# A change to a kernel

A Trainium2 kernel in raw Bass. Each change is traced through the code before it is run; then its result is given, and at the end why.

## The inputs

From the reference program:

~~~python
D_MODEL = 1024
BATCH = 1
SEQ = 512
DEPTH = 2
GRID_W = 64
CTX_LEN = 256
N_MIXERS = 3
DN_ALPHA = (2 * DEPTH) ** 0.25
DN_BETA = (8 * DEPTH) ** -0.25
LN_EPS = 1e-5
RK_HEAD = 64
RK_HEADS = D_MODEL // RK_HEAD
RK_DECAY_LORA = 64
RK_ICLR_LORA = 64
RK_GATE_LORA = 128
RK_DECAY_SCALE = math.exp(-0.5)
RK_GN_EPS = 64e-5
POOL_WINDOWS = (2, 4, 8, 16)
POOL_GROUP = D_MODEL // len(POOL_WINDOWS)
GDN_HEAD = 128
GDN_HEADS = D_MODEL // GDN_HEAD
GDN_CONV = 4
GDN_CHUNK = 64
GDN_NORM_EPS = 1e-6
GDN_IN = 4 * D_MODEL + 4 * GDN_HEADS
D_FF = 2816
N_EXPERTS = 8
TOP_K = 2
D_FF_EXPERT = 1408
N_RWKV_LAYERS = len(range(0, DEPTH, N_MIXERS))
N_POOL_LAYERS = len(range(1, DEPTH, N_MIXERS))
N_GDN_LAYERS = len(range(2, DEPTH, N_MIXERS))
N_DENSE_LAYERS = len(range(0, DEPTH, 2))
N_MOE_LAYERS = len(range(1, DEPTH, 2))
DEPTH_2 = 1
HEAD_DIM = 64
MIX_WIDTH = D_MODEL
WIDTH_A = MIX_WIDTH // 2
WIDTH_B = MIX_WIDTH - WIDTH_A
N_HEADS_A = WIDTH_A // HEAD_DIM
CONV_WIDTH = 3
def setup_inputs(seed=0):
    out = dict(first_inputs(seed))
    for name, value in second_inputs(seed + 1).items():
        if name != "x":
            out[name + "_2"] = value
    return out
def setup_inputs(seed=0):
    import zlib
    import numpy as np
    out = dict(_drawn_inputs(seed))
    spreads = {}
    factors = {'ctx': 5.675,
     'c_ctx': 5.844,
     'rk_w1': 3.408,
     'rk_w2': 3.507,
     'rk_k_k': 6.218,
     'rk_lnx_g': 3.09,
     'rk_lnx_b': 8.0,
     'moe_router_b': 5.662,
     'norm1_g_2': 3.198,
     'q_norm_a_2': 8.0,
     'k_norm_a_2': 8.0,
     'q_norm_b_2': 8.0,
     'k_norm_b_2': 8.0,
     'lambda_q1_2': 3.799,
     'lambda_k1_2': 3.555,
     'lambda_q2_2': 4.277,
     'lambda_k2_2': 3.64,
     'conv_b_2': 5.056}
    for name, (base, spread) in spreads.items():
        noise = np.random.default_rng([zlib.crc32(name.encode()), seed]).standard_normal(out[name].shape)
        drawn = base * np.exp(spread * noise) if base else spread * noise
        out[name] = jnp.asarray(drawn.astype(out[name].dtype))
    for name, factor in factors.items():
        out[name] = (out[name] * factor).astype(out[name].dtype)
    return out
~~~

## The kernel

This version passes the check below. Parts that the changes do not touch are left out, as marked.

~~~python
from contextlib import ExitStack
import numpy as np
from concourse import mybir
from concourse.bass import AP, IndirectOffsetOnAxis, ds
F32 = mybir.dt.float32
I32 = mybir.dt.int32
F32R = mybir.dt.float32r
ALU = mybir.AluOpType
ACT = mybir.ActivationFunctionType
AX = mybir.AxisListType.X
P = 128
D = 1024
KT = D // P
SEQ = 512
# ... lines 15 to 24 left out
ITEMS = 2 * SEQ // P + NE - 1
# ... lines 26 to 33 left out
GRID_W = 64
# ... lines 35 to 38 left out
SLOT = FT * P
WINDOWS = (2, 4, 8, 16)
PADW = 8
# ... lines 42 to 44 left out
for _name, _n in (("c", 24), ("cc", 24), ("adab", 144), ("lng", 32), ("lnb", 32), ("mu", 48), ("pair", 72),
                  ("pscale", 8), ("n1g", 8), ("n2g", 8), ("qna", 1), ("kna", 1), ("qnb", 1), ("knb", 1),
# ... lines 47 to 72 left out
class Ring:
    def __init__(self, nc, ctx):
        with nc.sbuf_tensor("w_ring_parts", [P, SLOTS * SLOT], F32R) as self.parts:
            pass
        self.all = ctx.enter_context(nc.sbuf_tensor("w_ring", [P, SLOTS * SLOT], F32))
        self.buf = [self.all[:, s * SLOT:(s + 1) * SLOT] for s in range(SLOTS)]
        self.loaded = [ctx.enter_context(nc.semaphore(f"w_loaded{s}")) for s in range(SLOTS)]
        self.used = [ctx.enter_context(nc.semaphore(f"w_used{s}")) for s in range(SLOTS)]
        self.drained = [ctx.enter_context(nc.semaphore(f"ps_drained{s}")) for s in range(SLOTS)]
        self.rounded = [ctx.enter_context(nc.semaphore(f"w_rounded{s}")) for s in range(SLOTS)]
        self.split = [ctx.enter_context(nc.semaphore(f"w_split{s}")) for s in range(SLOTS)]
# ... lines 84 to 95 left out
class Split:
    def __init__(self, nc, ctx, ring, name, width):
        self.nc, self.ring, self.width = nc, ring, width
        hi, lo = (ctx.enter_context(nc.sbuf_tensor(f"sb_{q}_{name}", [P, SLOTS, width], F32R)) for q in ("hi", "lo"))
# ... lines 100 to 131 left out
class Stream:
    EARLY, HALF = 9, FT // 2
    def __init__(self, kernel, ctx, name, up=FT):
        self.nc, self.ring, self.name, self.UP = kernel.nc, kernel.ring, name, up
        self.hi, self.lo = ([ctx.enter_context(self.nc.sbuf_tensor(f"sb_{q}_{name}{i}", [P, 2 * KT * P], F32R)) for i in range(2)]
# ... lines 137 to 145 left out
    def leading(self, act, item):
        n, at, width = self.where(item)
        before = item - 2
        if 0 <= before:
            if before >= self.UP and (before - self.UP) % 2 == 0:
                act.wait_ge(self.half, (before - self.UP) // 2 + 1)
            else:
                self.chunk_used(act, self.where(before)[0])
# ... lines 154 to 199 left out
class Entry:
    def __init__(self, kernel, ctx, name, src, own, gamma, beta, layer, scale, shift, SQ, R, H, HH=None, HL=None):
        self.k, self.nc, self.src, self.own, self.SQ, self.R, self.H, self.HH, self.HL = kernel, kernel.nc, src, own, SQ, R, H, HH, HL
# ... lines 203 to 209 left out
        self.act_m = kernel.marks(name + "_act", [f"q{k}" for k in self.squares] + ["root"] + [f"h{k}" for k in range(1, KT, 2)] * (HH is not None)
                                  + [f"x{k}" for k in range(KT)] * (center and HH is not None))
        self.dve_m = kernel.marks(name + "_dve", (["s01", "s23", "s03"] + [f"c{k}" for k in range(KT)] if center else
                                                  ["q7", "q6", "s67", "q5", "s57"]) + ["by"] + ["scaled"] * center + ["plus", "rec"]
                                  + [x for k in range(KT + 2) for x in [f"n{k}"] * (k < KT) + [f"h{k - 2}"] * (k >= 2 and k % 2 == 0)]
                                   * (HH is not None))
# ... lines 216 to 237 left out
    def scalar_sums(self, act, weights):
        S, dve_m, act_m = self.nc.scalar, self.dve_m, self.act_m
# ... lines 240 to 245 left out
        S.activation(self.R[:, :], self.k.ps[:, 7, :], ACT.Sqrt,
                     bias=self.k.tiny[:, 0:1] if self.center else self.k.tiny[:, 2:3]).then_inc(*act_m.did("root"))
        act.wait_ge(dve_m.sem, dve_m.at("plus"))
    def scalar(self, act, weights):
        S, dve_m, act_m = self.nc.scalar, self.dve_m, self.act_m
        self.scalar_sums(act, weights)
        for k in range(KT):
            act.wait_ge(dve_m.sem, dve_m.at(f"n{k}"))
            S.activation(self.HH[:, k, :], self.own[:, k, :], ACT.Identity, bias=self.cols[:, 1, k:k + 1],
                         scale=self.cols[:, 0, k:k + 1]).then_inc(self.k.s_hi, 1)
            if k % 2:
                S.activation(self.H[:, k, :], self.own[:, k, :], ACT.Identity, bias=self.cols[:, 1, k:k + 1],
                             scale=self.cols[:, 0, k:k + 1]).then_inc(*act_m.did(f"h{k}"))
        if self.center:
            for k in range(KT):
                S.activation(self.k.X[:, k, :], self.own[:, k, :], ACT.Identity, bias=self.beta[:, k:k + 1],
                             scale=self.gamma[:, k:k + 1]).then_inc(*act_m.did(f"x{k}"))
    def vector_sums(self, dve, weights):
        V, SQ, R, src, own, dve_m, act_m, ps = (self.nc.vector, self.SQ, self.R, self.src, self.own, self.dve_m, self.act_m, self.k.ps)
# ... lines 265 to 287 left out
        V.reciprocal(R[:, :], R[:, :]).then_inc(*dve_m.did("rec"))
        dve.wait_ge(dve_m.sem, dve_m.at("rec"))
    def vector(self, dve, weights):
        V, R, src, own, dve_m, act_m = self.nc.vector, self.R, self.src, self.own, self.dve_m, self.act_m
        self.vector_sums(dve, weights)
        def whole(k):
            if k % 2:
                dve.wait_ge(act_m.sem, act_m.at(f"h{k}"))
            else:
                dve.wait_ge(self.k.s_hi, self.k.parted + k + 1)
                V.tensor_scalar(self.H[:, k, :], own[:, k, :], self.cols[:, 0, k:k + 1], self.cols[:, 1, k:k + 1], ALU.mult,
                                ALU.add).then_inc(*dve_m.did(f"h{k}"))
                dve.wait_ge(dve_m.sem, dve_m.at(f"h{k}"))
            V.tensor_tensor(self.HL[:, k, :], self.H[:, k, :], self.HH[:, k, :].bitcast(F32), ALU.subtract).then_inc(self.k.s_lo, 1)
        for k in range(KT + 2):
            if k < KT:
                V.tensor_tensor(own[:, k, :], src[:, k, :], R[:, :], ALU.mult).then_inc(*dve_m.did(f"n{k}"))
            if k >= 2:
                whole(k - 2)
class Norm:
    def __init__(self, kernel, src, gamma, beta, layer, scale, shift, SQ, R):
        self.k, self.nc, self.src, self.gamma, self.beta, self.SQ, self.R = kernel, kernel.nc, src, gamma, beta, SQ, R
# ... lines 310 to 333 left out
    def scalar(self, act, weights):
        S, src, dve_m, act_m = self.nc.scalar, self.src, self.dve_m, self.act_m
# ... lines 336 to 340 left out
        S.activation(self.R[:, :], self.k.ps[:, 7, :], ACT.Sqrt, bias=self.k.tiny[:, 0:1]).then_inc(*act_m.did("root"))
        for k in range(KT):
            act.wait_ge(dve_m.sem, dve_m.at(f"n{k}"))
            S.activation(self.k.X[:, k, :], src[:, k, :], ACT.Identity, bias=self.beta[:, k:k + 1],
                         scale=self.gamma[:, k:k + 1]).then_inc(*act_m.did(f"x{k}"))
    def vector(self, dve, weights):
        V, src, SQ, R, ps, dve_m, act_m = self.nc.vector, self.src, self.SQ, self.R, self.k.ps, self.dve_m, self.act_m
# ... lines 348 to 356 left out
        V.reciprocal(R[:, :], R[:, :]).then_inc(*dve_m.did("rec"))
        dve.wait_ge(dve_m.sem, dve_m.at("rec"))
        for k in range(KT):
            V.tensor_tensor(src[:, k, :], src[:, k, :], R[:, :], ALU.mult).then_inc(*dve_m.did(f"n{k}"))
        mod = self.k.mod
        for k in range(KT):
            dve.wait_ge(act_m.sem, act_m.at(f"x{k}"))
            V.tensor_scalar(self.k.H[:, k, :], self.k.X[:, k, :], mod[:, self.layer, self.scale + k, 0:1],
# ... lines 365 to 393 left out
class Kernel:
# ... lines 395 to 398 left out
    def sb(self, ctx, name, *shape):
        return ctx.enter_context(self.nc.sbuf_tensor("sb_" + name, [P, *shape], F32))
    def right(self, ctx, name):
        return ctx.enter_context(self.nc.sbuf_tensor("sb_" + name, [P, KT, SEQ], F32, side="right"))
    def before(self, name, *shape):
        with self.nc.sbuf_tensor(f"sb_{name}", [P, *shape], F32) as early:
            pass
        return early
    def shared(self, ctx, name, *shape):
        with self.nc.sbuf_tensor(f"sb_{name}", [P, *shape], F32) as whole:
            pass
        return whole, ctx.enter_context(self.nc.sbuf_tensor(f"sb_{name}_rest", [P, *shape], F32R))
# ... lines 411 to 420 left out
    def col(self, name, i=0, n=1):
        a = COLS[name][0] + i
        return self.par[:, a:a + n]
# ... lines 424 to 429 left out
    def build(self):
        nc = self.nc
        with self.ctx:
# ... lines 433 to 439 left out
            self.ps = ctx.enter_context(nc.psum_tensor("ps", [P, 8, BANK], F32))
            b0 = self.b = ctx.enter_context(ExitStack())
            self.B0 = self.right(b0, "b0")
# ... lines 443 to 445 left out
            self.X = self.sb(ctx, "x", KT, SEQ)
            self.h, self.t = ctx.enter_context(ExitStack()), ctx.enter_context(ExitStack())
            self.H, self.T = self.sb(self.h, "hm", KT, SEQ), self.sb(self.t, "t", KT, SEQ)
            for stage in (self.rwkv_out, self.ffn, self.pool, self.moe, self.attention, self.convffn):
                if stage == self.ffn:
                    b0.close()
                    self.t.close()
                if stage == self.pool:
                    self.B0 = self.right(b0, "b0_again")
                if stage == self.convffn:
                    b0.close()
                    self.t.close()
                    self.h.close()
                    self.H = self.right(self.h, "hm_again")
                stage()
    def rwkv(self):
        YG = xr = self.B0
        with ExitStack() as mix:
# ... lines 464 to 467 left out
            with ExitStack() as parts:
                XKL, XVL, XVH = (parts.enter_context(self.nc.sbuf_tensor(f"sb_{n}", [P, KT, TOK], F32R)) for n in ("xk_lo", "xv_lo", "xv_hi"))
# ... lines 470 to 475 left out
    def opening(self, h, xx, xk, xv, xr, TW, TA, TG, s_wr, KV1, s_kst, XKL, XVL, XVH):
        nc, A, ring, ps, mod = self.nc, self.A, self.ring, self.ps, self.mod
        S, V, G = nc.scalar, nc.vector, nc.gpsimd
        NR, NADA = KT // 2, 8
        R = SEQ // GRID_W
# ... lines 481 to 498 left out
        with ExitStack() as st:
            KV0, row = self.sb(st, "kv0", 2, TOK), self.sb(st, "ada_row", 4, BANK)
            KV = (KV0, KV1)
            XKH = st.enter_context(nc.sbuf_tensor("sb_xk_hi", [P, KT, TOK], F32R))
# ... lines 503 to 513 left out
            with nc.Block() as block:
# ... lines 515 to 605 left out
                def _(act):
                    act.wait_ge(s_par, 16)
                    for v in range(2):
                        S.activation(self.cs[:, :, :, v], self.col(("c", "cc")[v], 0, 24).rearrange("p (a k) -> p a k", a=3),
# ... lines 610 to 686 left out
                def _(dve):
# ... lines 688 to 690 left out
                    V.tensor_tensor(mod[:, 0, 0:16, :], ps[:, 4, 0:32].rearrange("p (a b) -> p a b", b=2),
                                    self.col("adab", 0, 16).unsqueeze(2).broadcast_to([P, 16, 2]), ALU.add).then_inc(s_mod, 1)
# ... lines 693 to 709 left out
                    def mix(mu, dst, k, a):
                        return V.scalar_tensor_tensor(out=dst[:, k, :], in0=xx[:, k, a:TOK], scalar=self.col("mu", mu * 8 + k),
# ... lines 712 to 746 left out
                    for c in range(KT):
# ... lines 748 to 751 left out
                        if c in SUM_AT:
                            at = 16 + 4 * SUM_AT[c]
                            V.tensor_tensor(mod[:, 0, at:at + 16, 0],
                                            ps[:, 4 * b + 2, HALF:HALF + 32].rearrange("p (a b) -> p a b", b=2)[:, :, 0],
                                            self.col("adab", at, 16), ALU.add).then_inc(s_mod, 1)
# ... lines 757 to 778 left out
    def pairs(self, TW, TA, TG, YG, xr, s_wr, s_kst):
        nc, A, ring, ps = self.nc, self.A, self.ring, self.ps
        V, S, G = nc.vector, nc.scalar, nc.gpsimd
        N, QUADS = KT, NCH // 4
        NG, LAST, H6, MASKS = N * QUADS, 4, TOK // 2, 12
        FRONT = ("score", "trans", "first", "X", "T", "turn")
# ... lines 785 to 804 left out
        def quad(g):
# ... lines 806 to 821 left out
            for lev in range(LAST + 1):
                for head in "XT":
                    for n in cur:
                        out.append((p, f"{head}{lev}.{n}"))
                        if turns and (head == "X" or n % 4):
# ... lines 827 to 842 left out
        for p in range(N):
# ... lines 844 to 861 left out
            for i, x in enumerate(rec):
# ... lines 863 to 867 left out
                for at, (side, lo, hi) in enumerate(((early, first, turn - 8), (after, turn, stop))):
                    due = len(side) * min(max(i - lo, 0), hi - lo) // (hi - lo)
                    if at and done[0] < len(early):
                        continue
                    while done[at] < len(side) and (done[at] < due and (side[done[at]][2][0] != "G" or i not in quiet)
                                                    or done[at] and side[done[at]][2] in ("Aw0", "Aw1", "Aa0", "Aa1")
                                                    and side[done[at] - 1][2] == "P" + side[done[at]][2][1:]):
                        plan.append(side[done[at]])
# ... lines 876 to 883 left out
        pe_f = self.marks("front_pe", [x for x in fronts if x.rstrip("0123456789.") in ("score", "trans", "X", "T")])
# ... lines 885 to 887 left out
        dve_f = self.marks("front_dve", following(fronts, {"score": ["LK"], "first": ["first"], "X": ["x"], "turn": ["turn"]}))
# ... lines 889 to 898 left out
        with ExitStack() as st:
# ... lines 900 to 931 left out
            with nc.Block() as block:
# ... lines 933 to 967 left out
                def _(pool):
                    def feature(x, p):
# ... lines 970 to 1011 left out
                        if x == "R":
# ... lines 1013 to 1066 left out
                def _(pe):
# ... lines 1068 to 1126 left out
                    for kind, p, x in plan:
# ... lines 1128 to 1161 left out
                        if head == "score":
# ... lines 1163 to 1165 left out
                            if n == CCH:
                                pe.wait_ge(s_re, KT)
                                pe.wait_ge(f_pool.sem, f_pool.at("R", p))
# ... lines 1169 to 1196 left out
                        elif head == "X":
# ... lines 1198 to 1261 left out
                def _(act):
                    def feature(x, p):
# ... lines 1264 to 1305 left out
                        if x == "v":
# ... lines 1307 to 1309 left out
                            for parity, tokens in enumerate(heads):
                                for side, hh in enumerate(heads):
                                    last = S.activation(
                                        VT[hh, u, :, :].rearrange("p (g c q) n -> p g c q n", g=2, c=3, q=2)[:, :, :, parity, :],
                                        ps[tokens, 6:8, 0:3 * P].rearrange("p g (c h n) -> p g c h n", c=3, h=2)[:, :, :, side, :],
# ... lines 1315 to 1383 left out
                def _(dve):
                    def feature(x, p):
                        u = p % 2
                        if x.startswith("scan"):
                            d, c = int(x[4]), int(x[6])
                            lo, hi = SC_CUTS[c]
                            if c == 0:
# ... lines 1391 to 1393 left out
                                if p:
                                    dve.wait_ge(f_pool.sem, f_pool.at("R", p - 1))
# ... lines 1396 to 1419 left out
                    for kind, p, x in plan:
# ... lines 1421 to 1452 left out
                        elif head == "X":
# ... lines 1454 to 1468 left out
    def residual(self, name, src, n, m_tiles, k_tiles, moving, layer, gate, alpha, load_x=None, parts=False):
        with ExitStack() as st:
            split = None
            if parts:
                split = Split(self.nc, st, self.ring, name, m_tiles * k_tiles * P)
                split.whole = [moving(k) for k in range(k_tiles)]
                split.x_hi, split.x_lo = (st.enter_context(self.nc.sbuf_tensor(f"sb_{name}_{q}", [P, k_tiles, SEQ], F32R))
# ... lines 1476 to 1482 left out
    def residual_block(self, name, src, n, m_tiles, k_tiles, moving, layer, gate, alpha, load_x, split):
        nc, ring, ps, X = self.nc, self.ring, self.ps, self.X
        T = X if alpha is None else self.T
# ... lines 1486 to 1489 left out
        with nc.Block() as block:
            @block.sync
            def _(sp):
                if load_x is not None:
                    sp.dma_start(X[:, :, :], load_x).then_inc(s_x, 16)
# ... lines 1495 to 1511 left out
            def _(act):
# ... lines 1513 to 1519 left out
                if alpha is not None:
                    nc.scalar.activation(T[:, :, :], X[:, :, :], ACT.Copy, scale=alpha).then_inc(s_a, 1)
# ... lines 1522 to 1548 left out
    def norm(self, name, src, gamma, beta, layer, scale, shift):
        with ExitStack() as st:
            SQ, R = self.sb(st, name + "sq", KT, SEQ), self.sb(st, name + "r", SEQ)
            whole = Norm(self, src, gamma, beta, layer, scale, shift, SQ, R)
# ... lines 1553 to 1567 left out
    def ffn(self):
        nc, A, ring, ps, H, X, mod = self.nc, self.A, self.ring, self.ps, self.H, self.X, self.mod
        S, V = nc.scalar, nc.vector
# ... lines 1571 to 1577 left out
        with ExitStack() as st:
            HID, REST = self.shared(st, "hid", FT, SEQ)
            G, ACC = self.sb(st, "silu", SLOTS, SEQ), self.sb(st, "ada_acc", 2, BANK)
            AW = [H[:, 4 * i:4 * i + 4, :].rearrange("p k n -> p (k n)") for i in range(2)]
# ... lines 1582 to 1607 left out
            def ada_add(dve, j):
                layer, at = 1 + j // 12, 4 * (j % 12)
                dve.wait_ge(s_asum, j + 1)
                V.tensor_tensor(mod[:, layer, at:at + 4, 0], ps[:, 6 + j % 2, 0:8].rearrange("p (a b) -> p a b", b=2)[:, :, 0],
                                self.col("adab", 48 * layer + at, 4), ALU.add).then_inc(s_mod, 1)
            flow = Stream(self, st, "ffn")
            FEAT = st.enter_context(nc.sbuf_tensor("sb_ffn_features", [P, 2 * KT, SEQ], F32R))
            HH, HL = FEAT[:, 0:KT, :], FEAT[:, KT:2 * KT, :]
            NORM = self.before("ffn_squares", KT + 1, SEQ)
            EARLY = st.enter_context(nc.sbuf_tensor("sb_ffn_early", [P, flow.EARLY, SEQ], F32R))
            enter = Entry(self, st, "ln00", self.T, self.T, self.col("lng", 0, 8), self.col("lnb", 0, 8), 0, 32, 24,
                          NORM[:, 0:KT, :], NORM[:, KT, :], H, HH, HL)
# ... lines 1620 to 1625 left out
            with nc.Block() as block:
# ... lines 1627 to 1641 left out
                def _(pool):
                    enter.pool()
# ... lines 1644 to 1649 left out
                def _(pe):
                    enter.tensor(pe)
                    for c in range(FT):
                        flow.up(pe, ps, c, lambda k: HH[:, k, :], lambda k: HL[:, k, :], (self.s_lo, self.parted))
# ... lines 1654 to 1661 left out
                def _(act):
                    enter.scalar(act, lambda: flow.leading(act, 0))
                    for s, trip, c in steps(FT):
# ... lines 1665 to 1667 left out
                        if c == 12:
                            act.wait_ge(enter.act_m.sem, enter.act_m.at(f"x{KT - 1}"))
                            S.activation(X[:, :, :], X[:, :, :], ACT.Copy, scale=ALPHA).then_inc(s_scaled, 1)
# ... lines 1671 to 1680 left out
                def _(dve):
                    enter.vector(dve, lambda: flow.rest(dve, 0))
                    dve.wait_ge(enter.act_m.sem, enter.act_m.at(f"x{KT - 1}"))
# ... lines 1684 to 1698 left out
                    for c in range(KT):
# ... lines 1700 to 1706 left out
                        V.scalar_tensor_tensor(out=X[:, c, :], in0=ps[:, 2 * s, :], scalar=mod[:, 0, 40 + c, 0:1], in1=X[:, c, :],
# ... lines 1708 to 1717 left out
        self.T = self.right(self.t, "t_again")
    def pool(self):
        nc, ring, ps, X, T = self.nc, self.ring, self.ps, self.X, self.T
        V, S = nc.vector, nc.scalar
        R, WIDE = SEQ // GRID_W, GRID_W + 2 * PADW
# ... lines 1723 to 1730 left out
        with ExitStack() as st:
            pad = self.sb(st, "pad", KT, R, WIDE)
            sums = [self.sb(st, f"pad_sum{i}", 2, R, WIDE) for i in range(2)]
            gps = self.sb(st, "gps", KT)
            NORM = self.sb(st, "pool_squares", KT + 1, SEQ)
            enter = Entry(self, st, "ln01", X, X, self.col("lng", 8, 8), self.col("lnb", 8, 8), 1, 8, 0,
                          NORM[:, 0:KT, :], NORM[:, KT, :], None)
            def grid(x):
                return x.rearrange("p (r c) -> p r c", c=GRID_W)
            with nc.Block() as block:
# ... lines 1741 to 1744 left out
                def _(pool):
                    enter.pool()
# ... lines 1747 to 1749 left out
                def _(act):
                    enter.scalar_sums(act, lambda: None)
                    for k in order:
                        act.wait_ge(dve_m.sem, dve_m.at(f"n{k}"))
                        S.activation(pad[:, k, :, inside], grid(X[:, k, :]), ACT.Identity, bias=enter.cols[:, 1, k:k + 1],
                                     scale=enter.cols[:, 0, k:k + 1]).then_inc(*act_m.did(f"h{k}"))
                    for k in order:
                        S.activation(X[:, k, :], X[:, k, :], ACT.Identity, bias=enter.beta[:, k:k + 1],
                                     scale=enter.gamma[:, k:k + 1]).then_inc(*act_m.did(f"x{k}"))
                    for k in order:
                        act.wait_ge(act_m.sem, act_m.at(f"x{k}"))
                        S.activation(T[:, k, :], X[:, k, :], ACT.Copy, scale=ALPHA).then_inc(s_a, 1)
                @block.tensor
                def _(pe):
                    enter.tensor(pe, (0, 18))
# ... lines 1765 to 1775 left out
                def _(dve):
                    def mine(name):
                        dve.wait_ge(dve_m.sem, dve_m.at(name))
                    enter.vector_sums(dve, lambda: None)
                    for k in order:
                        V.tensor_tensor(X[:, k, :], X[:, k, :], enter.R[:, :], ALU.mult).then_inc(*dve_m.did(f"n{k}"))
                    dve.wait_ge(s_zero, 2)
                    for g in groups:
# ... lines 1784 to 1796 left out
                        for j in range(2):
                            last = V.tensor_tensor(grid(Q[:, 2 * g + j, :]), a[:, j, :, inside],
                                                   self.con("rcnt", g * GRID_W, GRID_W).unsqueeze(1).broadcast_to(
                                                       [P, R, GRID_W]), ALU.mult)
# ... lines 1801 to 1806 left out
                    V.tensor_tensor(gps[:, :], self.col("pscale", 0, 8), self.mod[:, 1, 16:24, 0], ALU.mult).then_inc(
# ... lines 1808 to 1814 left out
    def moe(self):
        with ExitStack() as st:
            self.row_at = st.enter_context(self.nc.sbuf_tensor("sb_row_at", [P, TT, 2], I32))
            self.items = st.enter_context(self.nc.sbuf_tensor("sb_items", [P, ITEMS + 2], I32))
# ... lines 1819 to 1821 left out
        self.norm("ln11", self.T, self.col("lng", 24, 8), self.col("lnb", 24, 8), 1, 8, 0)
    def token_rows(self, buf, t):
        return buf[:, 2 * t:2 * t + 2, :].rearrange("p a n -> p (a n)")
    def experts(self):
        nc, A, ring, ps, H = self.nc, self.A, self.ring, self.ps, self.H
# ... lines 1827 to 1835 left out
        V, S = nc.vector, nc.scalar
# ... lines 1837 to 1857 left out
        with ExitStack() as st:
            def parted(name, *shape):
                return (st.enter_context(nc.sbuf_tensor(f"sb_{name}_{q}", [P, *shape], F32R)) for q in ("hi", "lo"))
            XI = self.sb(st, "x_in", D)
            G, HR = self.sb(st, "esilu", 2, HCOL), self.sb(st, "hid_rows", FE)
            YO = self.sb(st, "y_rows_out", D)
            (XH, XL), (HH, HL) = parted("x_feat", KT, P), parted("hid_feat", 12, P)
            with nc.sbuf_tensor("sb_moe_w_first", [P, SLOT], F32):
                SQ = self.before("moe_squares", KT + 1, SEQ)
            WH, WL = parted("moe_w", SLOTS, SLOT)
            whole = Norm(self, self.T, self.col("lng", 16, 8), self.col("lnb", 16, 8), 1, 32, 24, SQ[:, 0:KT, :], SQ[:, KT, :])
            raw = [*ring.buf, *(t[:, :, :].rearrange("p k n -> p (k n)")[:, 0:SLOT] for t in (self.B0, self.H, self.T))]
# ... lines 1870 to 1878 left out
            before, steps = G[:, 0, 0:P], self.sb(st, "steps", 4 + ITEMS)
# ... lines 1880 to 1889 left out
            with nc.Block() as block:
# ... lines 1891 to 1893 left out
                def _(sp):
# ... lines 1895 to 1906 left out
                    sp.dma_start(before[:, :], A["before"]).then_inc(s_rc, 16)
# ... lines 1908 to 1932 left out
                def _(pe):
# ... lines 1934 to 1950 left out
                    pe.matmul(ps[:, 6, 0:P], self.con("ones"), before[:, :], start=True, stop=True).then_inc(s_number, 1)
                    self.keep_warm(pe, 5, 3)
                    for k in range(KT):
                        pe.wait_ge(whole.dve_m.sem, whole.dve_m.at(f"h{k}"))
                        last = pe.matmul(ps[0:NE, 4, :], rw[:, k * NE:(k + 1) * NE], H[:, k, :], start=(k == 0), stop=(k == KT - 1))
                    last.then_inc(s_l, 1)
                    for t in range(TT):
                        for g in range(2):
# ... lines 1959 to 1961 left out
                            for k in range(4):
                                last = pe.transpose(ps[:, n % 4, k * P:(k + 1) * P], H[:, 4 * g + k, t * P:(t + 1) * P],
# ... lines 1964 to 1972 left out
                    for t in range(TT):
                        for u in range(t + 1):
                            last = pe.matmul(ps[:, 7, t * NE:(t + 1) * NE], before[:, :] if u == t else self.con("ones"),
# ... lines 1976 to 1993 left out
                    with pe.Fori(0, n) as i:
                        for c in range(ROUND):
# ... lines 1996 to 2011 left out
                            else:
# ... lines 2013 to 2017 left out
                                for k in range(ET):
# ... lines 2019 to 2026 left out
                                    last = three(ps[:, YB[j % 2], 0:YCOL], HH[:, k, :], HL[:, k, :], WH[:, s, w], WL[:, s, w],
# ... lines 2028 to 2030 left out
                def _(act):
# ... lines 2032 to 2055 left out
                    with act.Fori(0, n) as i:
                        def turned(b):
                            act.wait_ge(pe_m.sem, pe_m.at(f"t{b}", i))
                            w = min(4, ET - 4 * b)
                            S.activation(HH[:, 4 * b:4 * b + w, :], ps[:, HTB[b], 0:w * P].rearrange(
# ... lines 2061 to 2081 left out
                def _(dve):
# ... lines 2083 to 2201 left out
                    with dve.Fori(0, n) as i:
                        def turned(b):
                            dve.wait_ge(act_m.sem, act_m.at(f"t{b}", i))
                            w = min(4, ET - 4 * b)
                            V.tensor_tensor(HL[:, 4 * b:4 * b + w, :], ps[:, HTB[b], 0:w * P].rearrange("p (k n) -> p k n", n=P),
                                            HH[:, 4 * b:4 * b + w, :].bitcast(F32), ALU.subtract).then_inc(*dve_m.did(f"t{b}"))
# ... lines 2208 to 2247 left out
    def collect(self):
        nc, A, ps, T, X = self.nc, self.A, self.ps, self.T, self.X
        V, S = nc.vector, nc.scalar
        YA, YB = self.B0, self.H
# ... lines 2252 to 2254 left out
        with nc.Block() as block:
# ... lines 2256 to 2263 left out
            def _(act):
                S.activation(T[:, :, :], X[:, :, :], ACT.Copy, scale=ALPHA).then_inc(s_t, 1)
            @block.tensor
            def _(pe):
                self.keep_warm(pe, 7, 8)
                for t in range(TT):
                    pe.wait_ge(dve_m.sem, dve_m.at(f"b{t}"))
                    for m in range(KT):
                        last = pe.transpose(ps[:, m, t * P:(t + 1) * P], YA[:, 2 * t + m // 4, (m % 4) * P:(m % 4 + 1) * P],
                                            self.con("id"))
                        if t == TT - 1:
                            last.then_inc(s_pe, 1)
                pe.wait_ge(s_left, 1)
                self.keep_warm(pe, 0, 4)
            @block.vector
            def _(dve):
                for t in range(TT):
                    ya, yb = self.token_rows(YA, t), self.token_rows(YB, t)
                    dve.wait_ge(s_in[t], 32)
                    V.tensor_scalar(ya, ya, self.gates[:, t, 0:1], None, ALU.mult).then_inc(*dve_m.did(f"a{t}"))
                    dve.wait_ge(dve_m.sem, dve_m.at(f"a{t}"))
                    V.scalar_tensor_tensor(out=ya, in0=yb, scalar=self.gates[:, t, 1:2], in1=ya,
                                           op0=ALU.mult, op1=ALU.add).then_inc(*dve_m.did(f"b{t}"))
                dve.wait_ge(s_t, 1)
                for m in range(KT):
                    dve.wait_ge(s_pe, m + 1)
                    last = V.scalar_tensor_tensor(out=T[:, m, :], in0=ps[:, m, :], scalar=self.mod[:, 1, 40 + m, 0:1],
                                                  in1=T[:, m, :], op0=ALU.mult, op1=ALU.add)
                    if m == 0:
                        last.then_inc(s_left, 1)
    def attention(self):
        nc, A, ring, ps, X, T, H, mod = self.nc, self.A, self.ring, self.ps, self.X, self.T, self.H, self.mod
        V, S = nc.vector, nc.scalar
        with ExitStack() as st:
            NORM = self.before("qkv_squares", KT + 1, SEQ)
            QK = self.sb(st, "qk", 16, SEQ)
            VV = self.sb(st, "vv", 2, TT, BANK)
            lam = self.sb(st, "lamv", 8)
            s_g = [self.sem(f"bias_loaded{u}") for u in range(2)]
            self.qkv(QK, VV, lam, NORM, s_g[0])
            O = self.B0
            self.heads(QK, VV, lam, O, s_g)
        self.residual("wout", A["w_out"], 4, 2, KT, lambda k: self.B0[:, k, :], 2, 16, None, parts=True)
    def first_bias(self, sp, dst, sem, t, width):
        for i, head in ((2, t + 8), (0, 2 * t), (1, 2 * t + 1)):
            sp.dma_start(dst[:, i, :], self.toeplitz(head, width)).then_inc(sem, 16)
    def qkv(self, QK, VV, lam, NORM, s_g):
        nc, A, ring, ps, H = self.nc, self.A, self.ring, self.ps, self.H
        V, S = nc.vector, nc.scalar
        NV = 4
        s_vo, s_sq, s_sum, s_root, s_rec = (self.sem(f"qkv_{q}") for q in ("vout", "sq", "sums", "root", "rec"))
        s_sel, s_sp, s_nn = self.sem("head_sums_in"), self.sem("qk_spread"), self.sem("qk_normed")
        lam_d, lam_p, lam_a = self.marks("lam_dve", ["prod", "sub", "lam"]), self.sem("lam_pe"), self.sem("lam_act")
        s_b = [self.sem(f"bias_{q}") for q in ("in", "pe", "act", "out")]
        NQ, ALL = 8, 8 + NV
        self.b.close()
        self.t.close()
        with nc.sbuf_tensor("sb_qkv_hh", [P, KT, SEQ], F32R, side="right") as HH:
            with nc.sbuf_tensor("sb_qkv_hl", [P, KT, SEQ], F32R, side="right") as HL:
                pass
        self.T, self.B0 = self.right(self.t, "t_more"), self.right(self.b, "b0_more")
        with ExitStack() as st:
# ... lines 2326 to 2333 stand in the diff
                    for c in range(ALL):
                        s, trip = c % SLOTS, c // SLOTS
                        sp.wait_ge(ring.used[s], ring.used_at(s, trip - 1))
                        sp.dma_start(ring.buf[s][:, 0:2 * KT * P], A["w_qk"][c] if c < NQ else A["w_v"][c - NQ]).then_inc(
                            ring.loaded[s], 16)
                        if c == 1:
                            sp.dma_start(tab[0:33, :], A["bias_table"]).then_inc(s_b[0], 16)
                            sp.dma_start(oh[0:33, :], A["bucket_onehot"]).then_inc(s_b[0], 16)
                        if c == 2:
                            sp.dma_start(sums[:, :, :], A["head_sums"]).then_inc(s_sel, 16)
                            for j in range(4):
                                sp.dma_start(spread[32 * j:32 * j + 32, j::4, :], A["head_spread"][:, j::4, :]).then_inc(s_sel, 16)
                        if c == 6:
                            sp.wait_ge(s_b[2], 2)
                            sp.dma_start(A["bias_rows"], row[0:12, :]).then_inc(s_b[3], 16)
                    sp.wait_ge(s_b[3], 16)
                    sp.wait_ge(flow.w_lo, NQ + 2)
                    self.first_bias(sp, ring.all[:, 0:3 * GW].rearrange("p (a b) -> p a b", a=3), s_g, 0, GW)
                @block.tensor
                def _(pe):
                    def three(out, x_hi, x_lo, w_hi, w_lo, first, end):
                        pe.matmul(out, x_hi, w_lo, start=first, stop=False)
                        pe.matmul(out, x_lo, w_hi, start=False, stop=False)
                        return pe.matmul(out, x_hi, w_hi, start=False, stop=end)
                    def values(c, tiles):
                        half = c % 2
                        for q in tiles:
                            for k in range(4):
                                kt, at = 4 * half + k, k * BANK
                                last = three(ps[:, 4 + q, :], HH[:, kt, q * P:(q + 1) * P], HL[:, kt, q * P:(q + 1) * P],
                                             flow.hi[c % 2][:, at:at + BANK], flow.lo[c % 2][:, at:at + BANK],
                                             half == 0 and k == 0, half == 1 and k == 3)
                        return last
                    def squares(lo, hi):
                        for i in range(lo, hi):
                            j = 32 * (i % 4)
                            last = pe.matmul(ps[j:j + 32, 0, :], sums[:, i, :], SQ[:, i % KT, :], start=(i < 4), stop=(i >= 12))
                        last.then_inc(s_sum, 1)
                    def spreads(lo):
                        for i in range(lo, lo + 4):
                            j = 32 * (i % 4)
                            if i >= 4:
                                pe.wait_ge(s_nn, i - 3)
                            pe.matmul(ps[:, i % 4, :], spread[j:j + 32, i, :], R[j:j + 32, :], start=True, stop=True).then_inc(s_sp, 1)
                    enter.tensor(pe)
                    for c in range(NQ):
                        s = c % SLOTS
                        pe.wait_ge(flow.w_lo, c + 1)
                        pe.wait_ge(ring.drained[s], ring.drained_at(s, c // SLOTS - 1))
                        for m in range(2):
                            for k in range(KT):
                                at = (2 * k + m) * P
                                if c == 0 and m == 0:
                                    pe.wait_ge(self.s_lo, self.parted + k + 1)
                                last = three(ps[:, 2 * s + m, :], flow.hi[c % 2][:, at:at + P], flow.lo[c % 2][:, at:at + P],
                                             HH[:, k, :], HL[:, k, :], k == 0, k == KT - 1)
                        last.then_inc(ring.used[s], 1)
                        if c == 2:
                            pe.wait_ge(s_b[0], 32)
# ... lines 2393 to 2425 left out
                def _(act):
                    enter.scalar(act, lambda: flow.leading(act, 0))
# ... lines 2428 to 2452 left out
                    S.activation(R[:, :], ps[:, 0, :], ACT.Sqrt, bias=self.tiny[:, 2:3]).then_inc(s_root, 1)
# ... lines 2454 to 2457 left out
                def _(dve):
                    V.tensor_tensor(lam[:, 0:2], self.col("lam", 0, 4).rearrange("p (a b) -> p a b", b=2)[:, :, 0],
                                    self.col("lam", 0, 4).rearrange("p (a b) -> p a b", b=2)[:, :, 1],
                                    ALU.mult).then_inc(*lam_d.did("prod"))
                    enter.vector(dve, lambda: flow.rest(dve, 0))
# ... lines 2463 to 2469 left out
                    V.reciprocal(R[:, :], R[:, :]).then_inc(s_rec, 1)
                    flow.rest(dve, NQ + 3)
                    for i in range(16):
                        dve.wait_ge(s_sp, i + 1)
                        V.scalar_tensor_tensor(out=QK[:, i, :], in0=ps[:, i % 4, :],
                                               scalar=self.col(("qna", "kna", "qnb", "knb")[i // 4]), in1=QK[:, i, :],
# ... lines 2476 to 2480 left out
    def heads(self, QK, VV, lam, O, s_g):
        nc, ps = self.nc, self.ps
        V, S, G = nc.vector, nc.scalar, nc.gpsimd
# ... lines 2484 to 2486 left out
        OUT, OUTB, WIDE = 6, 7, 5
# ... lines 2488 to 2519 left out
        with ExitStack() as st:
# ... lines 2521 to 2523 left out
            flat = self.H[:, :, :].rearrange("p k n -> p (k n)")
# ... lines 2525 to 2536 left out
            with nc.Block() as block:
# ... lines 2538 to 2661 left out
                def _(dve):
# ... lines 2663 to 2668 left out
                    V.tensor_scalar(gain[:, :], self.col("sub"), 1.0 - LAMBDA_INIT, None, ALU.mult).then_inc(s_gain, 1)
# ... lines 2670 to 2676 left out
                            dve.wait_ge(pe_m.sem, pe_m.at(f"s{n}"))
                            scores(n, 0)
                        j = n - 1
                        if t1 is not None:
                            dve.wait_ge(act_m.sem, act_m.at(f"e{j}.1"))
                            V.reciprocal(inv[:, j, :], sums[:, j, :]).then_inc(*dve_m.did(f"r{j}"))
                        if kind1 == 1:
                            dve.wait_ge(dve_m.sem, dve_m.at(f"r{j}"))
                            V.tensor_scalar(inv[:, j, 1:2], inv[:, j, 1:2], lam[:, 5:6], sums[:, j, 0:1], ALU.mult, ALU.mult).then_inc(
                                *dve_m.did(f"l{j}"))
                        if t is not None:
                            scores(n, 1)
                        if kind1 == 1:
                            dve.wait_ge(dve_m.sem, dve_m.at(f"l{j}"))
                            x = PR[:, 2 * (j % 3), :]
                            V.scalar_tensor_tensor(out=x, in0=PR[:, 2 * (j % 3) + 1, :], scalar=inv[:, j, 1:2], in1=x, op0=ALU.mult,
                                                   op1=ALU.add).then_inc(*dve_m.did(f"c{j}"))
                        if kind2 == 0:
                            dve.wait_ge(pe_m.sem, pe_m.at(f"t{n - LAG_TURN}"))
                            V.tensor_copy(PT[:, 2 * (n % 2) + 1, :], ps[:, 5, :]).then_inc(*dve_m.did(f"p{n - LAG_TURN}"))
                        x = tile_at(n, MEAN)
                        if x is not None:
                            V.tensor_tensor(mean[:, 1, :], inverses(x), inverses(x), ALU.mult).then_inc(*dve_m.did(f"sq{x}"))
                            dve.wait_ge(dve_m.sem, dve_m.at(f"sq{x}"))
                            dve.wait_ge(pe_m.sem, pe_m.at(f"sum{x}"))
                            V.tensor_tensor(mean[:, 0, :], ps[:, OUTB, 0:2 * TT].rearrange("p (a b) -> p a b", b=2)[:, :, 0],
                                            mean[:, 1, :], ALU.mult).then_inc(*dve_m.did(f"mean{x}"))
                        x = tile_at(n, WIDE_A)
                        if x is not None:
                            dve.wait_ge(act_m.sem, act_m.at(f"root{x}"))
                            V.tensor_tensor(scale[:, x, :], mean[:, 0, :], inverses(x), ALU.mult).then_inc(*dve_m.did(f"scale{x}"))
                        x = tile_at(n, OUT_A)
                        if x is not None:
                            dve.wait_ge(pe_m.sem, pe_m.at(f"wa{x}"))
                            dve.wait_ge(act_m.sem, act_m.at(f"ua{x}"))
                            V.tensor_tensor(O[:, x, :], O[:, x, :], ps[:, WIDE, ::-1], ALU.mult).then_inc(*dve_m.did(f"oa{x}"))
                        x = out_b(n)
                        if x is not None:
                            if x == 0:
                                dve.wait_ge(s_gain, 1)
                            dve.wait_ge(pe_m.sem, pe_m.at(f"wb{x}"))
                            V.scalar_tensor_tensor(out=O[:, x + 4, :], in0=ON[:, 0, ::-1], scalar=gain[:, 0:1],
                                                   in1=ps[:, WIDE if x + 1 < TT else 0, ::-1], op0=ALU.mult,
                                                   op1=ALU.mult).then_inc(*dve_m.did(f"ob{x}"))
    def toeplitz(self, head, width):
        a = self.A["bias_rows"]
        x = a[ds(head, 1), 0:1]
        return AP(x.tensor, x.offset, [(1, P), (1, width)])
    def convffn(self):
        nc, A, ring, ps, X, H, mod = self.nc, self.A, self.ring, self.ps, self.X, self.H, self.mod
        V, S = nc.vector, nc.scalar
        W = 2 * KT * P + 8
        cv = [self.sem(f"conv{s}") for s in range(SLOTS)]
        hid = [self.sem(f"conv_hid{s}") for s in range(SLOTS)]
        sl = [self.sem(f"conv_silu{s}") for s in range(SLOTS)]
        s_z = self.sem("conv_zero")
        with ExitStack() as st:
            HID, REST = self.shared(st, "chid", FT, SEQ)
            UP = self.sb(st, "up", SLOTS, 2, SEQ + 2)
            CV, PC = self.sb(st, "cv", SLOTS, 2, SEQ), self.sb(st, "convw", FT, 8)
# ... lines 2737 to 2746 stand in the diff
                    return EARLY[:, k, :]
                k -= flow.EARLY
                return HH[:, k, :] if k < KT else HL[:, k - KT, :]
            def hidden_lo(k):
                return REST[:, k, :]
            def whole(k):
                return HID[:, k, :]
            with nc.Block() as block:
                @block.sync
                def _(sp):
                    sp.dma_start(PC[:, :, :], A["conv_cols"]).then_inc(s_pc, 16)
                    for n in range(FT + KT):
                        s, trip = n % SLOTS, n // SLOTS
                        sp.wait_ge(ring.used[s], ring.used_at(s, trip - 1))
                        if n < FT:
                            sp.dma_start(ring.buf[s][:, 0:2 * KT * P], A["w_up"][n]).then_inc(ring.loaded[s], 16)
                        else:
                            sp.dma_start(ring.buf[s][:, 0:FT * P], A["w_down"][n - FT]).then_inc(ring.loaded[s], 16)
                    for c in range(KT):
                        s, trip = (FT + c) % SLOTS, (FT + c) // SLOTS
                        sp.wait_ge(ring.drained[s], ring.drained_at(s, trip))
                        sp.dma_start(A["out"][:, c, :], X[:, c, :]).then_inc(s_o[c], 16)
                    for c in range(KT):
                        sp.wait_ge(s_o[c], 16)
                @block.tensor
                def _(pe):
                    enter.tensor(pe)
                    for c in range(FT):
                        flow.up(pe, ps, c, lambda k: HH[:, k, :], lambda k: HL[:, k, :], (self.s_lo, self.parted))
                    for c in range(KT):
                        flow.down(pe, ps, c, hidden_hi, hidden_lo)
                @block.gpsimd
                def _(pool):
                    for q in (*cv, *hid):
                        pool.sem_inc(q, 1)
                    nc.gpsimd.memset(UP[:, :, :, :], 0.0).then_inc(s_z, 1)
                @block.scalar
                def _(act):
                    enter.scalar(act, lambda: flow.leading(act, 0))
                    act.wait_ge(s_z, 1)
                    for c in range(FT):
                        s, trip = c % SLOTS, c // SLOTS
                        flow.leading(act, c + 1)
                        flow.chunk_used(act, c)
                        act.wait_ge(cv[s], trip * 6 + 1)
                        S.activation(UP[:, s, :, 1:SEQ + 1], ps[:, 2 * s:2 * s + 2, :], ACT.Copy).then_inc(
                            ring.drained[s], 1)
                        act.wait_ge(cv[s], trip * 6 + 7)
                        S.activation(CV[:, s, 1, :], CV[:, s, 1, :], ACT.Silu).then_inc(sl[s], 1)
                        if 1 <= c <= flow.EARLY:
                            act.wait_ge(hid[(c - 1) % SLOTS], (c - 1) // SLOTS + 2)
                            S.activation(hidden_hi(c - 1), whole(c - 1), ACT.Copy).then_inc(flow.x_hi, 1)
                    for k in range(flow.EARLY, FT):
                        if k == flow.HALF:
                            flow.leading(act, FT + 1)
                        act.wait_ge(hid[k % SLOTS], k // SLOTS + 2)
                        S.activation(hidden_hi(k), whole(k), ACT.Copy).then_inc(flow.x_hi, 1)
                    for item in range(FT + 2, FT + 2 * KT):
                        flow.leading(act, item)
                @block.vector
                def _(dve):
                    enter.vector(dve, lambda: flow.rest(dve, 0))
# ... lines 2809 to 2832 left out
                    for c in range(KT):
# ... lines 2834 to 2837 left out
                        V.scalar_tensor_tensor(out=X[:, c, :], in0=ps[:, 2 * s, :], scalar=mod[:, 2, 40 + c, 0:1], in1=X[:, c, :],
# ... lines 2839 to 2875 left out
def _layout(z):
# ... lines 2877 to 2891 left out
    put("n1g", _cols(g["norm1_g_2"][0]))
    put("n2g", _cols(g["norm2_g_2"][0]))
# ... lines 2894 to 2910 left out
    def side(x, y):
# ... lines 2912 to 2914 left out
    a["w_kv"] = side(g["rk_w_rkv"][0, 1], g["rk_w_rkv"][0, 2])
    a["w_r"] = _blocks(g["rk_w_rkv"][0, 0], 2 * P)
    a["w_ffn13"] = side(g["ffn_w1"][0], g["ffn_w3"][0])
# ... lines 2918 to 2922 left out
    a["before"] = np.triu(np.ones((P, P), np.float32), 1)
# ... lines 2924 to 2942 left out
    a["w_up"] = side(up[:, :FF], up[:, FF:])
# ... lines 2944 to 2947 left out
def _buckets():
# ... lines 2949 to 2951 left out
    large = 7 + np.searchsorted(edge, n, side="right")
# ... lines 2953 to 2975 left out
~~~

## The check

Each version is built for the chip and then run in the instruction-level simulator with its race detector on. The run must end, and the outputs must be finite and agree with the reference within bounds. A version can fail by a data race, a semaphore race, a deadlock, NaN or inf, wrong values, a read of memory that it has not written, or a refusal by the build. The simulator fills memory that was never written with NaN and refuses most reads of bytes that still belong to an earlier tile. The race detector takes semaphore waits and drains, with what follows from them, as order. Queue order serves between TensorE's matmuls and transposes, except in the row-tile case below; on another engine it does not order a compute instruction's write after an earlier compute instruction's read, whatever the distance. It also counts as data races, when nothing orders them, two engines on one PSUM bank and 32-partition quadrant, reads included; two matmuls from different row tiles of one tiling mode into one bank and quadrant; and two Pool instructions in which different Q7 cores both read or both write the same 16 partitions, the cores being counted from each operand's start partition. A wait on an engine's compute instruction covers its earlier compute instructions. Most reads of SBUF or PSUM bytes last written under another tensor's name are refused, padding included.

## Change 1, to the kernel above

~~~diff
--- before.py
+++ after.py
@@ -2326,8 +2326,9 @@
             SQ, R = H, self.sb(st, "qk_r", SEQ)
             sums, spread = self.sb(st, "head_sums", 16, 32), self.sb(st, "head_spread", 16, P)
             tab, oh, row = self.sb(st, "tab", 12), self.sb(st, "onehot", 1024), self.sb(st, "biasrow", 1024)
+            enter = Entry(self, st, "rms1", self.X, H, self.col("n1g", 0, 8), None, 2, 8, 0, NORM[:, 0:KT, :], NORM[:, KT, :], H, HH, HL)
+            self.sb(st, "qkv_gap", 1080)
             flow = Stream(self, st, "qkv", ALL)
-            enter = Entry(self, st, "rms1", self.X, H, self.col("n1g", 0, 8), None, 2, 8, 0, NORM[:, 0:KT, :], NORM[:, KT, :], H, HH, HL)
             with nc.Block() as block:
                 @block.sync
                 def _(sp):
@@ -2737,10 +2738,10 @@
             flow = Stream(self, st, "conv")
             HH = st.enter_context(nc.sbuf_tensor("sb_conv_hh", [P, KT, SEQ], F32R))
             NORM = self.before("conv_squares", KT + 1, SEQ)
+            self.h.close()
+            HL = st.enter_context(nc.sbuf_tensor("sb_conv_hl", [P, KT, SEQ], F32R))
+            enter = Entry(self, st, "rms2", X, H, self.col("n2g", 0, 8), None, 2, 32, 24, NORM[:, 0:KT, :], NORM[:, KT, :], H, HH, HL)
             EARLY = st.enter_context(nc.sbuf_tensor("sb_conv_early", [P, flow.EARLY, SEQ], F32R))
-            self.h.close()
-            HL = self.h.enter_context(nc.sbuf_tensor("sb_conv_hl", [P, KT, SEQ], F32R, side="right"))
-            enter = Entry(self, st, "rms2", X, H, self.col("n2g", 0, 8), None, 2, 32, 24, NORM[:, 0:KT, :], NORM[:, KT, :], H, HH, HL)
             s_pc, s_o = self.sem("convw_in"), [self.sem(f"stored{c}") for c in range(KT)]
             def hidden_hi(k):
                 if k < flow.EARLY:
~~~

### Trace

1. Hunks.
 - qkv: `enter = Entry(... "rms1" ...)` now comes before `flow = Stream(self, st, "qkv", ALL)`. A new unused tensor `qkv_gap` of 1080 floats (4320 B) sits between them.
 - convffn: `self.h.close()`, `HL` and `enter` now come before `EARLY`. `HL` leaves the right side (`self.h`) for the left side (`st`). No semaphore, wait or instruction is edited.

2. qkv order. `Entry` and `Stream` are host objects, so in SBUF moving them shifts left-side addresses only. `NORM` came from `self.before("qkv_squares", KT + 1, SEQ)`, 9*512*4 = 18432 B, and lies under `QK` (16*512*4 = 32768 B). Neither `enter`'s storage nor `flow` touches it. `qkv_gap` is never read. This closes.

3. qkv space. Printed sizes before the gap are QK 32768, VV 16384, lam 32, R 2048, sums 2048, spread 8192, tab/oh/row 8240, and stream parts 4*8192 = 32768. The ring, X, H, T, B0, parameters and constants come on top, but `SLOTS` and the constants stand in omitted lines. The total cannot be formed, so a refusal remains possible but unshown.

4. convffn, old layout. `NORM = self.before("conv_squares", KT + 1, SEQ)` is released at once. The next left-side tensor was `EARLY`, [9, 512], also 18432 B. It covered all of `NORM`, so anything `Entry` allocated came after both.

5. convffn, new layout, offsets from the start of `NORM`. `SQ` = `NORM[:, 0:KT, :]` is 0 to 16384, and `R` = `NORM[:, KT, :]` is 16384 to 18432. `HL` is [8, 512] F32R, 0 to 16384. The next left-side allocation starts at 16384, exactly at `R`. Does `Entry` allocate there? Its constructor takes `ctx` and the call passes `st`. Marks are made by `kernel.marks(...)` without `ctx`. `self.cols[:, 1, k:k + 1]` and `self.cols[:, 0, k:k + 1]` are its own per-partition tensor. The allocation line is omitted, but `ctx` has this evident use. `cols`, [2, 8] floats, 64 B, therefore falls on 16384 to 16448, the first 16 columns of `R`.

6. Is `SQ` over `HL` harmful? `HL[:, 0, :]` is first written in `whole(0)`, after `dve.wait_ge(self.k.s_hi, ...)`. ACT counts `s_hi` after waiting on `n0`, which follows `rec`, the root and hence the PE sums that read `SQ`. The middle and last k follow the same chain, so `HL` is safe. It no longer shares bytes with `H`, which removes an alias. No right-side tensor is taken after the close.

7. Is `EARLY` over the tail of `R` harmful? `EARLY` begins after `cols` and covers the rest of `R`. ACT first writes it at c = 1, `S.activation(hidden_hi(c - 1), ...)`. `enter.scalar` has by then waited through `n7`, and the DVE instruction marked `n7` is the last reader of `R`. This closes.

8. `cols` against `R`. The rms marks on DVE run `"q7", "q6", "s67", "q5", "s57"`, `"by"`, `"plus"`, `"rec"`. ACT writes all 512 columns of `R` with `Sqrt`, then waits for `plus`. DVE then runs `V.reciprocal(R[:, :], R[:, :])`, marked `rec`, the last mark before `n0`. The coefficient work belongs to `by` and `plus`, ahead of `rec`. The last write to bytes 16384 to 16448 is thus made by the reciprocal, under `conv_squares`.

9. The first reader after that, k = 0: `act.wait_ge(dve_m.sem, dve_m.at("n0"))`, then `S.activation(self.HH[:, k, :], ..., bias=self.cols[:, 1, k:k + 1], scale=self.cols[:, 0, k:k + 1])`. It reads offsets 16384 and 16416 under the name of `cols`, while they hold reciprocals from `R`. The check refuses this. k = 4 and k = 7 read the same 64 B.

10. Could a race be met sooner? The ACT root waits for `plus` only after its write, so the DVE writes of `cols` may be unordered with it. The waits before the root are in omitted lines, so this is possible but not shown.

11. Forecast. The foreign read of `cols` follows on every schedule, because `rec` precedes `n0`, and it ranks first. The possible ACT/DVE race on the same 64 B ranks second, the unformed qkv space total third. The remaining doubt is the omitted allocation line in `Entry`. The version is expected to stop on reading another tensor's bytes.

Verdict before the run: it reads memory that it has not written, or goes out of bounds (chance of passing: 10 in 100).

### Result

The version failed with a data race.

~~~text
RaceCondition: Single-core race (core 0)
WRITE(sb_conv_squares) without proper synchronization with prior op WRITE(sb_rms2_cols) which is DVE instruction #2769, but this WRITE is only synchronized with DVE instructions through #2768.
Prior Instruction I-27442 : DVE TensorTensor out=[dt.float32@sb_rms2_cols_set:[[16, 128], [1, 8]]] in=[dt.float32@sb_params_set+392:[[409, 128], [1, 8]], dt.float32@sb_mod_set+256:[[288, 128], [2, 8]]] op=AluOpType.mult  update:S[rms2_dve]++1
Current Instruction I-27146 : ACT Activation wait:S[rms2_pe]>=1 out=[dt.float32@sb_conv_squares_set+4096:[[4608, 128], [1, 512]]] in=[dt.float32@ps_set+3584:[[4096, 128], [1, 512]], dt.float32@sb_tiny_set+2:[[8, 128], [1, 1]], 1, 0] func=ActivationFunctionType.Sqrt  update:S[rms2_act]++1
~~~

## Trying a fix

Step 10 names this race on step 5's bytes: DVE #2769, the prior TensorTensor, writes `sb_rms2_cols`, while the current ACT Sqrt writes `R` in `sb_conv_squares`, synchronized only through #2768. `NORM` must leave those bytes; early `HID` rows hold it without extra space, keeping the new allocation order.

~~~diff
--- before.py
+++ after.py
@@ -2738,5 +2738,5 @@
             flow = Stream(self, st, "conv")
             HH = st.enter_context(nc.sbuf_tensor("sb_conv_hh", [P, KT, SEQ], F32R))
-            NORM = self.before("conv_squares", KT + 1, SEQ)
+            NORM = HID[:, 0:KT + 1, :]
             self.h.close()
             HL = st.enter_context(nc.sbuf_tensor("sb_conv_hl", [P, KT, SEQ], F32R))
~~~

`cols` now shares no bytes with `R`. The nine rows fit in `HID`'s 22 and have the same dtype. `HID` output starts after `enter.vector`; PE's reads of the squares precede the root, and `R`'s row 8 is reused much later, after PE and ACT waits. No space is added. The remaining risk is an omitted early use of `HID`, or `EARLY` reaching the released bytes of `H`, though `EARLY` is written only after the norm. Chance of passing: 84 in 100.

The patched version passed the check.

The run confirms that the race is gone and that the new order of `HL`, `enter` and `EARLY` passes, though it was not run on a chip. The patch cures the fault: `cols` and `R` no longer share bytes. It gives up the early-released buffer: the squares and `R` now lie in rows of `HID`, and the new order of `HL`, `enter` and `EARLY` stays. The forecast guessed at left-out lines for when `HID` is written and which waits precede row 8.

## Why change 1 failed

The deciding rule comes from the check: writes of two engines to the same bytes need an order that semaphore waits or drains give. The Trainium skill's overview likewise calls unsynced concurrent access a real hazard. Before the change `EARLY` covered all of `NORM`, so `cols` lay beyond `R`.

A chip would be harmed. Even if the two writes fell in a lucky order, `V.reciprocal(R[:, :], R[:, :])` overwrites the coefficients before ACT reads them as scale and bias.

The trace in hindsight. Steps 5 and 8 found the right 64 bytes, and step 10 named the race as possible, since the waits before the root are left out. Step 11 went wrong in ranking: it put the foreign read of `cols` first and expected the version to stop there, although the racing Sqrt comes earlier: root, then `rec`, then `n0`.

The printed code gave the hint. `scalar_sums` issues the Sqrt with `.then_inc(*act_m.did("root"))` and only afterwards runs `act.wait_ge(dve_m.sem, dve_m.at("plus"))`. That wait, like those on `n0` to `n7` in `scalar`, can order ACT's reads of `cols` but not the Sqrt's write. Step 8 itself placed the coefficient work at `by` and `plus`. Its finding that the reciprocal writes last is right, but it does not settle whether ACT's own earlier write was ordered with the `cols` write.

The foreign read, the trace's favoured fault, is absent from the patched version, since `cols` and `R` no longer overlap. The space doubt of step 3 is closed too: the patched version builds with the qkv allocations unchanged.

To carry over. When a change reorders allocations over a buffer that was released early but is still in use, compute which bytes each later tensor takes, small ones included. For each overlap, look for what orders each two accesses of which at least one writes, and take the earliest such pair before any later read.
